# A change to a kernel

A Trainium2 kernel in raw Bass. Each change is traced through the code before it is run; then its result is given, and at the end why.

## The inputs

From the reference program:

~~~python
D_MODEL = 1024
BATCH = 1
SEQ = 512
DEPTH = 2
N_MIXERS = 2
N_HEADS = 16
HEAD_DIM = D_MODEL // N_HEADS
Q_BLOCK = 128
SGU_CHUNK = 128
SGU_WIDTH = 2 * D_MODEL
SGU_GROUPS = 16
SGU_GROUP_DIM = SGU_WIDTH // SGU_GROUPS
FFN_HIDDEN = ((8 * D_MODEL // 3 + 255) // 256) * 256
N_ATTN_LAYERS = (DEPTH + 1) // 2
N_SGU_LAYERS = DEPTH // 2
NORM_EPS = 1e-6
LN_EPS = 1e-5
kernel_name = "fox_gmlp_interleaved_hybrid"
_drawn_inputs = setup_inputs
def setup_inputs(seed: int = 0) -> dict:
    key = jax.random.key(seed)
    ks = jax.random.split(key, 20)
    f32 = jnp.float32
    D = D_MODEL
    def nrm(k, shape, fan_in):
        return jax.random.normal(k, shape, f32) * (fan_in ** -0.5)
    def gain(k, shape):
        return 1.0 + 0.05 * jax.random.normal(k, shape, f32)
    x = jax.random.normal(ks[0], (BATCH, SEQ, D), f32)
    mixer_norm_w = gain(ks[1], (DEPTH, D))
    attn_w_in = nrm(ks[2], (N_ATTN_LAYERS, D, 3 * D + N_HEADS), D)
    attn_b_f = jax.random.uniform(ks[3], (N_ATTN_LAYERS, N_HEADS), f32, 1.0, 6.0)
    attn_w_out = nrm(ks[4], (N_ATTN_LAYERS, D, D), D)
    sgu_w_in = nrm(ks[5], (N_SGU_LAYERS, D, 2 * SGU_WIDTH), D)
    sgu_ln_g = gain(ks[6], (N_SGU_LAYERS, SGU_WIDTH))
    sgu_ln_b = 0.02 * jax.random.normal(ks[7], (N_SGU_LAYERS, SGU_WIDTH), f32)
    sgu_w_s = nrm(ks[8], (N_SGU_LAYERS, SGU_GROUPS, SGU_CHUNK, SGU_CHUNK), SGU_CHUNK)
    sgu_b_s = 1.0 + 0.1 * jax.random.normal(ks[9], (N_SGU_LAYERS, SGU_GROUPS, SGU_CHUNK), f32)
    sgu_w_out = nrm(ks[10], (N_SGU_LAYERS, SGU_WIDTH, D), SGU_WIDTH)
    ffn_norm_w = gain(ks[11], (DEPTH, D))
    ffn_w_in = nrm(ks[12], (DEPTH, D, 2 * FFN_HIDDEN), D)
    ffn_w_out = nrm(ks[13], (DEPTH, FFN_HIDDEN, D), FFN_HIDDEN)
    final_norm_w = gain(ks[14], (D,))
    return {"x": x, "mixer_norm_w": mixer_norm_w, "attn_w_in": attn_w_in,
            "attn_b_f": attn_b_f, "attn_w_out": attn_w_out, "sgu_w_in": sgu_w_in,
            "sgu_ln_g": sgu_ln_g, "sgu_ln_b": sgu_ln_b, "sgu_w_s": sgu_w_s,
            "sgu_b_s": sgu_b_s, "sgu_w_out": sgu_w_out, "ffn_norm_w": ffn_norm_w,
            "ffn_w_in": ffn_w_in, "ffn_w_out": ffn_w_out, "final_norm_w": final_norm_w}
def setup_inputs(seed=0):
    import zlib
    import numpy as np
    out = dict(_drawn_inputs(seed))
    spreads = {}
    factors = {'sgu_ln_g': 3.29, 'sgu_ln_b': 8.0}
    for name, (base, spread) in spreads.items():
        noise = np.random.default_rng([zlib.crc32(name.encode()), seed]).standard_normal(out[name].shape)
        drawn = base * np.exp(spread * noise) if base else spread * noise
        out[name] = __import__('jax').numpy.asarray(drawn.astype(out[name].dtype))
    for name, factor in factors.items():
        out[name] = (out[name] * factor).astype(out[name].dtype)
    return out
~~~

## The kernel

This version passes the check below. Parts that the changes do not touch are left out, as marked.

~~~python
from contextlib import ExitStack
import concourse.bass as bass
from concourse import mybir
F32 = mybir.dt.float32
F32R = mybir.dt.float32r
ALU = mybir.AluOpType
ACT = mybir.ActivationFunctionType
P = 128
T = 512
D = 1024
KD = D // P
TT = T // P
H = 16
HD = D // H
PAIRS = H // 2
STEPS = 2 * TT
G = 16
GW = 2 * D
F = 2816
KF = F // P
KG = GW // P
CW = 256
KC = 8
NORM_EPS = 1e-6
LN_EPS = 1e-5
MASKED = 3.0e38
HALF = (slice(0, HD), slice(HD, P))
PHASES = [("v", 4, 8), ("qk", 8, 16), ("ao", 4, 8), ("in0", 22, 44), ("out0", 12, 8),
          ("sv", 8, 16), ("su", 8, 16), ("so", 8, 8), ("in1", 22, 44), ("out1", 12, 8)]
CHUNK0, TILE0 = {}, {}
_c = _t = 0
for _name, _chunks, _tiles in PHASES:
    CHUNK0[_name], TILE0[_name] = _c, _t
    _c += _chunks
    _t += _tiles
CHUNKS = _c
RES0 = {"ao": 0, "out0": 8, "so": 16, "out1": 24}
NORM_ROW = {0: 0, 1: 16, 2: 8, 3: 24}
class Count:
    def __init__(self, sem):
        self.sem, self.n, self.turn = sem, 0, 0
    def inc(self, ins):
        ins.then_inc(self.sem, 1)
        self.n += 1
        return self.now()
    def now(self):
        return self.turn + self.n
class Loop:
    def __init__(self, eng, first, end, own=()):
        self.eng, self.first, self.end, self.own = eng, first, end, own
    def __enter__(self):
        self.fori = self.eng.Fori(self.first, self.end)
        self.i = self.fori.__enter__()
        self.start = [c.n for c, _ in self.own]
        for c, rise in self.own:
            c.turn = (self.i - self.first) * rise
        return self.i
    def __exit__(self, *a):
        out = self.fori.__exit__(*a)
        for (c, rise), n in zip(self.own, self.start):
            assert a[0] is not None or c.n - n == rise, (c.sem, c.n - n, rise)
            c.n, c.turn = n + rise * (self.end - self.first), 0
        return out
def ge(eng, sem, value):
    if not isinstance(value, int) or value > 0:
        eng.wait_ge(sem, value)
def wait_tile(eng, e, first_done, pair, w_used, chunk):
    if e == 0:
        eng.wait_ge(first_done, pair + 1)
    else:
        eng.wait_ge(w_used, chunk + 1)
def trunk_kernel(nc, x, mixer_norm_w, attn_w_in, attn_b_f, attn_w_out, sgu_w_in, sgu_ln_g, sgu_ln_b,
                 sgu_w_s, sgu_b_s, sgu_w_out, ffn_norm_w, ffn_w_in, ffn_w_out, final_norm_w, out):
    ctx = ExitStack()
    with ctx:
        top = [32 + nc.sbuf_base]
        def at(name, shape, dt, offset):
            return nc.alloc_sbuf_tensor_at(name, shape, dt, offset=offset)
        def place(name, shape, dt=F32):
            size = 4
            for s in shape[1:]:
                size *= s
            t = at(name, shape, dt, top[0])
            top[0] += -(-size // 32) * 32
            return t
        def sem(name):
            return ctx.enter_context(nc.semaphore(name))
# ... lines 88 to 92 left out
        xl = place("xl", [P, KD, T], F32R)
        raw = place("raw", [P, 2, KC, CW])
        wh = place("wh", [P, 2, KC, CW], F32R)
        wl = place("wl", [P, 2, KC, CW], F32R)
        tmp = place("tmp", [P, 4, T])
        rms = place("rms", [P, T])
# ... lines 99 to 111 left out
        V = place("V", [P, TT, D])
# ... lines 113 to 126 left out
        S = place("S", [P, 2, T])
        E = place("E", [P, 2, T])
        ET = place("ET", [P, 2, T])
# ... lines 130 to 158 left out
        c_dram = nc.dram_tensor("c_scratch", (H, T), F32).ap()
        bank = [ctx.enter_context(nc.psum_tensor(f"bank{b}", [P, T], F32)) for b in range(8)]
# ... lines 161 to 209 left out
        et_ready = sem("et_ready")
        pv_done = sem("pv_done")
        o_ready = sem("o_ready")
        o_turned = sem("o_turned")
        oh_done = sem("oh_done")
        ol_done = sem("ol_done")
# ... lines 216 to 241 left out
        w_view = {
            "v": attn_w_in[0].rearrange("(k p) n -> p k n", p=P),
            "qk": attn_w_in[0].rearrange("(k p) n -> p k n", p=P),
            "ao": attn_w_out[0].rearrange("(k p) n -> p k n", p=P),
            "in0": ffn_w_in[0].rearrange("(k p) n -> p k n", p=P),
# ... lines 247 to 253 left out
        def apart(eng):
            eng.sem_inc(passed[eng.engine], 1)
        block = ctx.enter_context(nc.Block())
        @block.sync
        def _(sp):
            for t in range(TT):
                sp.dma_start(x_tok[:, t, :], x[0, t * P:(t + 1) * P, :]).then_inc(x_loaded[t], 16)
            def load(slot, n, parts):
                ge(sp, w_lo, n - 1)
                for dst, src in parts:
                    sp.dma_start(dst, src).then_inc(w_loaded[slot], 16)
            def whole(phase, slot, n, col, k0=0, ks=KC):
                h = ks // 2
                load(slot, n, [(raw[:, slot, 0:h, :], w_view[phase][:, k0:k0 + h, bass.ds(col, CW)]),
                               (raw[:, slot, h:ks, :], w_view[phase][:, k0 + h:k0 + ks, bass.ds(col, CW)])])
# ... lines 269 to 274 left out
            def load_qk(p, slot):
                w = w_view["qk"]
                load(slot, CHUNK0["qk"] + p, [(raw[:, slot, :, 0:P], w[:, :, bass.ds(p * P, P)]),
                                              (raw[:, slot, :, P:CW], w[:, :, bass.ds(p * P + D, P)])])
            def load_c(p, slot):
                ge(sp, s_shifted, STEPS * (p - 1))
                sp.dma_start(c_bc[:, slot, :, :], c_dram[bass.ds(p * 2, 2), :].partition_broadcast(P))\
                    .then_inc(c_loaded[slot], 16)
# ... lines 283 to 289 left out
            with Loop(sp, 0, PAIRS // 2 - 1) as i:
                for b in range(2):
                    load_qk(i * 2 + (b + 2), b)
                    load_c(i * 2 + (b + 2), b)
            def stream(phase, turns, body, first=0):
                with Loop(sp, first, turns) as i:
                    body(i, CHUNK0[phase])
            def columns(phase, col0=0):
                def body(i, n0):
                    for b in range(2):
                        whole(phase, b, i * 2 + (n0 + b), i * (2 * CW) + (col0 + b * CW))
                return body
            def ffn_in(phase):
                def body(i, n0):
                    for b in range(2):
                        whole(phase, b, i * 2 + (n0 + b), i * CW + b * F)
                return body
            def deep(phase, cuts):
                def body(i, n0):
                    n = 0
                    for b in range(2):
                        k0 = 0
                        for ks in cuts:
                            whole(phase, n % 2, i * (2 * len(cuts)) + (n0 + n), i * (2 * CW) + b * CW, k0, ks)
                            k0 += ks
                            n += 1
                return body
# ... lines 317 to 323 left out
            def load_ln(c, slot):
                ge(sp, gated, 2 * (c - 1))
                for dst, src in ((gbc, sgu_ln_g[0:1, bass.ds(c * CW, CW)]), (bbc, sgu_ln_b[0:1, bass.ds(c * CW, CW)]),
                                 (sbc, sgu_b_s.rearrange("l g t -> l (g t)")[:, bass.ds(c * CW, CW)])):
                    sp.dma_start(dst[:, slot, :], src.partition_broadcast(P)).then_inc(ln_loaded[slot], 16)
# ... lines 329 to 346 left out
        def _(pool):
# ... lines 348 to 359 left out
            def clear_sum(norm):
                ge(pool, summed, norm - 1)
                step.inc(nc.gpsimd.memset(sqsum[:, :], 0.0))
                pool.wait_ge(pool_step, step.now())
            def add_square(r, slot):
                pool.wait_ge(sq_done, r + 1)
                ge(pool, sq_added, r)
                nc.gpsimd.tensor_tensor(sqsum[:, :], sqsum[:, :], sq[:, slot, :], ALU.add).then_inc(sq_added, 1)
            def sum_pass(name, norm):
                clear_sum(norm)
                for b in range(2):
                    add_square(RES0[name] + b, b)
                with Loop(pool, 1, KD // 2) as i:
                    for b in range(2):
                        add_square(i * 2 + (RES0[name] + b), b)
            def ffn(layer):
                with Loop(pool, 0, KF // 2) as i:
                    for b in range(2):
                        pool.wait_ge(silu_done, i * 2 + (layer * KF + b + 1))
                        nc.gpsimd.tensor_tensor(tmp[:, b, :], tmp[:, b, :], rms[:, :], ALU.mult).then_inc(gr_done, 1)
# ... lines 380 to 385 left out
            def gains(c, slot):
                pool.wait_ge(vc_done, (c + 1) * TT)
                pool.wait_ge(ln_loaded[slot], c * 24 + (48 - 24 * slot))
                for g in range(2):
                    v = vt[:, bass.ds(c * 2 + g, 1), :, :].rearrange("p a t d -> p (a t) d")
                    gain = gbc[:, slot, g * P:(g + 1) * P].unsqueeze(1).broadcast_to([P, TT, P])
                    bias = bbc[:, slot, g * P:(g + 1) * P].unsqueeze(1).broadcast_to([P, TT, P])
                    step.inc(nc.gpsimd.tensor_tensor(v, v, gain, ALU.mult))
                    pool.wait_ge(pool_step, step.now())
                    apart(pool)
                    nc.gpsimd.tensor_tensor(v, v, bias, ALU.add).then_inc(vn_done, 1)
# ... lines 397 to 405 left out
        def _(act):
            def upper(slot, n, ks=KC, parts=1):
                for _ in upper_parts(slot, n, ks, parts):
                    pass
            def upper_parts(slot, n, ks=KC, parts=1):
                act.wait_ge(w_loaded[slot], n * 16 + (32 - 16 * slot))
                ge(act, w_used, n - 1)
                for q in range(parts):
                    k0, k1 = ks * q // parts, ks * (q + 1) // parts
                    ins = nc.scalar.activation(wh[:, slot, k0:k1, :], raw[:, slot, k0:k1, :], ACT.Copy)
                    if q == parts - 1:
                        ins.then_inc(w_hi, 1)
                    yield
            def residual(name, k, slot, norm):
                r = k + RES0[name]
                act.wait_ge(tile_free, k + (TILE0[name] + 1))
                if norm < 4:
                    w = nw[:, bass.ds(k + NORM_ROW[norm], 1)]
                    nc.scalar.activation(xh[:, bass.ds(k, 1), :].rearrange("p a t -> p (a t)"),
                                         xT[:, bass.ds(k, 1), :].rearrange("p a t -> p (a t)"),
                                         ACT.Copy, scale=w).then_inc(xh_done, 1)
                ge(act, sq_added, r - 1)
                apart(act)
                nc.scalar.activation(sq[:, slot, :], xT[:, bass.ds(k, 1), :].rearrange("p a t -> p (a t)"),
                                     ACT.Square).then_inc(sq_done, 1)
            def norm_root(norm):
                act.wait_ge(mean_done, norm + 1)
                nc.scalar.activation(cols[:, 0, :], cols[:, 1, :], ACT.Sqrt).then_inc(std_done, 1)
            def norm_rows(n):
                act.wait_ge(spread, n + 1)
                nc.scalar.activation(rms[:, :], ps_s[0][:, :], ACT.Copy).then_inc(rms_done, 1)
# ... lines 437 to 469 left out
            def exps(p, s, b):
                i, n = s % TT, (s % TT + 1) * P
                S0 = p * STEPS + s
                act.wait_ge(s_shifted, S0 + 1)
                ge(act, et_done, S0 - 1)
                nc.scalar.activation(E[:, s % 2, 0:n], S[:, s % 2, 0:n], ACT.Exp, bias=smin[:, s % 2:s % 2 + 1],
                                     scale=-1.0, accum_out=rsum[:, b, s:s + 1]).then_inc(e_done, 1)
            def copy_turned(p, s):
                n = (s % TT + 1) * P
                S0 = p * STEPS + s
                act.wait_ge(et_done, S0 + 1)
                ge(act, pv_done, S0 - 1)
                nc.scalar.activation(ET[:, s % 2, 0:n], ps_t[:, 0:n], ACT.Copy).then_inc(et_ready, 1)
            def out_upper(p):
                act.wait_ge(o_turned, p + 1)
                nc.scalar.activation(oh[:, bass.ds(p, 1), :].rearrange("p a t -> p (a t)"), ps_t[:, :], ACT.Copy)\
                    .then_inc(oh_done, 1)
            def queries_upper(p, b):
                act.wait_ge(tile_free, p * 2 + (TILE0["qk"] + 1))
                for a in range(2):
                    r = HALF[a]
                    ins = nc.scalar.activation(q_both[r, b, a, :], tmp[r, 0, :], ACT.Copy)
                ins.then_inc(qh_done, 1)
            def keys_upper(p, a, b):
                act.wait_ge(tile_free, p * 2 + (TILE0["qk"] + 2))
                for half in HALF:
                    ins = nc.scalar.activation(k_both[half, b, a, :], tmp[HALF[a], 1, :], ACT.Copy)
                ins.then_inc(kh_done, 1)
            def attend(p, b, first, last):
                split = upper_parts(b, p + (CHUNK0["qk"] + 2), KC, 3)
                for s in range(STEPS):
                    if s == 6 and not first:
                        out_upper(p - 1)
                    if s == STEPS - 1 and not last:
                        keys_upper(p + 1, 0, 1 - b)
                    exps(p, s, b)
                    if s >= 1:
                        copy_turned(p, s - 1)
                    elif not first:
                        copy_turned(p - 1, STEPS - 1)
                    next(split, None)
                    if s == 3 and not last:
                        queries_upper(p + 1, 1 - b)
                if not last:
                    keys_upper(p + 1, 1, 1 - b)
                if last:
                    copy_turned(p, STEPS - 1)
                    out_upper(p)
# ... lines 518 to 525 left out
            def residual_pass(name, norm, cuts):
                per = 2 * len(cuts)
                def half(i):
                    for n in range(per):
                        if n % len(cuts) == len(cuts) - 1:
                            if name == "ao":
                                upper(n % 2, i * per + (CHUNK0[name] + n + 2))
                            for e in range(2):
                                k = i * 4 + (n // len(cuts) * 2 + e)
                                residual(name, k, e, norm)
                        size = cuts[(n + 2) % len(cuts)] if n + 2 < per else KC
                        if name != "ao":
                            upper(n % 2, i * per + (CHUNK0[name] + n + 2), size)
# ... lines 539 to 567 left out
                    upper(b, i * 2 + (CHUNK0["sv"] + b + 2))
            norm_rows(2)
            act.wait_ge(var_ready, 1)
            nc.scalar.activation(cols[:, 0, :], lncol[:, :, 1], ACT.Sqrt, bias=eps[:, 1:2]).then_inc(lnstd_done, 1)
            with Loop(act, 0, 4) as i:
                for b in range(2):
                    for e in range(2):
                        act.wait_ge(tile_free, i * 4 + (TILE0["su"] + 2 * b + e + 1))
                        nc.scalar.activation(tmp[:, e, :], tmp[:, e, :], ACT.Gelu).then_inc(u_done, 1)
                    upper(b, i * 2 + (CHUNK0["su"] + b + 2))
                    for e in range(2):
                        act.wait_ge(gated, i * 4 + (2 * b + e + 1))
                        nc.scalar.activation(gh[:, bass.ds(i * 4 + (2 * b + e), 1), :].rearrange("p a t -> p (a t)"),
                                             tmp[:, 2 + e, :], ACT.Copy).then_inc(gh_done, 1)
            residual_pass("so", 3, (8, 8))
            ffn_in("in1", 1, 3)
            for n in range(12):
                if n == 11:
                    nc.scalar.activation(cols[0:1, 2, 0:1], eps[0:1, 2:3], ACT.Sqrt)
                if n % 3 == 2:
                    for e in range(2):
                        k = n // 3 * 2 + e
                        residual("out1", k, e, 4)
                if n + 2 < 12:
                    upper(n % 2, CHUNK0["out1"] + n + 2, 6 if n % 3 == 0 else KC)
                if n == 0:
                    act.wait_ge(w_used, CHUNK0["out1"])
                    act.dma_start(fw[:, :], final_norm_w.rearrange("(a d) -> a d", a=1).partition_broadcast(P))\
                        .then_inc(fw_loaded, 16)
            norm_root(4)
            act.wait_ge(r_done, 5)
            act.wait_ge(y_copied, KD)
            for t in (1, 3):
                nc.scalar.activation(y[:, t, :], y[:, t, :], ACT.Copy, scale=rcol[:, t:t + 1]).then_inc(y_scaled_act, 1)
        @block.vector
        def _(dve):
            step = Count(dve_step)
            def chained(ins):
                dve.wait_ge(dve_step, step.inc(ins))
            def tile_of(buf, k):
                return buf[:, bass.ds(k, 1), :].rearrange("p a t -> p (a t)")
            def lower_parts(slot, n, ks=KC, parts=1):
                dve.wait_ge(w_hi, n + 1)
                ge(dve, w_used, n - 1)
                for q in range(parts):
                    k0, k1 = ks * q // parts, ks * (q + 1) // parts
                    ins = nc.vector.tensor_tensor(wl[:, slot, k0:k1, :], raw[:, slot, k0:k1, :],
                                                  wh[:, slot, k0:k1, :].bitcast(F32), ALU.subtract)
                    if q == parts - 1:
                        ins.then_inc(w_lo, 1)
                    yield
            def lower(slot, n, ks=KC):
                for _ in lower_parts(slot, n, ks):
                    pass
            def input_lower(r, k, norm):
                dve.wait_ge(xh_done, r + (KD + 1))
                nc.vector.scalar_tensor_tensor(out=tile_of(xl, k), in0=tile_of(xT, k),
                                               scalar=nw[:, bass.ds(k + NORM_ROW[norm], 1)],
                                               in1=tile_of(xh, k).bitcast(F32), op0=ALU.mult,
                                               op1=ALU.subtract).then_inc(xl_done, 1)
            def newton(out_, mean, root, r, t):
                chained(nc.vector.reciprocal(r, root))
                chained(nc.vector.tensor_tensor(t, r, r, ALU.mult))
                chained(nc.vector.tensor_tensor(t, t, mean, ALU.mult))
                chained(nc.vector.tensor_scalar(t, t, -0.5, 1.5, ALU.mult, ALU.add))
                return nc.vector.tensor_tensor(out_, r, t, ALU.mult)
            def norm_scale(norm):
                if norm > 0:
                    dve.wait_ge(summed, norm)
                else:
                    dve.wait_ge(xsq_done, TT)
                ins = nc.vector.tensor_scalar(cols[:, 1, :], ps_s[1][:, 0:TT] if norm > 0 else xsq[:, :], 1.0 / D,
                                              NORM_EPS, ALU.mult, ALU.add)
                if norm == 4:
                    chained(ins)
                    dve.wait_ge(summed, 5)
                    ins = nc.vector.scalar_tensor_tensor(out=cols[:, 1, :], in0=ps_s[0][:, 0:TT], scalar=1.0 / D,
                                                         in1=cols[:, 1, :], op0=ALU.mult, op1=ALU.add)
                ins.then_inc(mean_done, 1)
                dve.wait_ge(std_done, norm + 1)
                newton(rcol[:, :], cols[:, 1, :], cols[:, 0, :], cols[:, 2, :], cols[:, 3, :]).then_inc(r_done, 1)
                dve.wait_ge(r_done, norm + 1)
            dve.wait_ge(consts, 6)
            dve.wait_ge(nw_turned, 1)
            nc.vector.tensor_copy(nw[:, :], bank[0][:, 0:32]).then_inc(nw_ready, 1)
            dve.wait_ge(nw_ready, 1)
            norm_scale(0)
            lower(0, 0)
            for k in range(KD):
                dve.wait_ge(xh_done, k + 1)
                if k == 0:
                    nc.vector.tensor_copy(xT[:, k, :], bank[k][:, :])
                nc.vector.scalar_tensor_tensor(out=xl[:, k, :], in0=bank[k][:, :], scalar=nw[:, k:k + 1],
                                               in1=xh[:, k, :].bitcast(F32), op0=ALU.mult,
                                               op1=ALU.subtract).then_inc(xl_done, 1)
            lower(1, 1)
            dve.wait_ge(wf_hi, 1)
            nc.vector.tensor_tensor(wfl[:, :, :], wf[:, :, :], wfh[:, :, :].bitcast(F32), ALU.subtract)\
                .then_inc(wf_lo, 1)
            def values(c, m):
                for t in range(TT):
                    if t % 2 == 0:
                        wait_tile(dve, t // 2, first_done, m // 2, w_used, c)
                    ins = nc.vector.tensor_scalar(V[:, t, c * CW:(c + 1) * CW],
                                                  dense[(m + t // 2) % 4][:, t % 2 * CW:(t % 2 + 1) * CW],
                                                  rcol[:, t:t + 1], None, ALU.mult)
                    if t % 2 == 1:
                        ins.then_inc(tile_free, 1)
            ones_row = ones[0:H, 0:1].broadcast_to([H, T])
            for c in range(4):
                values(c, TILE0["v"] + 2 * c)
                lower(c % 2, c + 2)
                if c == 1:
                    dve.wait_ge(f_done, 1)
                    dve.wait_ge(rms_done, 1)
                    chained(nc.vector.tensor_tensor(fz[:, :], ps_o[0:H, :], rms[0:H, :], ALU.mult))
                    chained(nc.vector.tensor_scalar(fz[:, :], fz[:, :], bf[:, 0:1], None, ALU.add))
                    nc.vector.scalar_tensor_tensor(out=fa[:, :], in0=fz[:, :], scalar=-1.0, in1=fz[:, :],
                                                   op0=ALU.mult, op1=ALU.max).then_inc(fz_done, 1)
                if c == 2:
                    dve.wait_ge(fe_done, 2)
                    chained(nc.vector.scalar_tensor_tensor(out=fz[:, :], in0=fz[:, :], scalar=0.0, in1=fa[:, :],
                                                           op0=ALU.min, op1=ALU.subtract))
                    nc.vector.tensor_tensor_scan(cT[:, :], ones_row, fz[:, :], 0.0, ALU.mult, ALU.add)\
                        .then_inc(c_ready, 1)
            def queries(p, b):
                dve.wait_ge(first_done, p + (TILE0["qk"] // 2 + 1))
                nc.vector.scalar_tensor_tensor(out=tmp[:, 0, :], in0=dense[2 * b][:, :], scalar=-(HD ** -0.5),
                                               in1=rms[:, :], op0=ALU.mult, op1=ALU.mult)\
                    .then_inc(tile_free, 1)
            def keys(p, b):
                dve.wait_ge(w_used, p + (CHUNK0["qk"] + 1))
                nc.vector.tensor_tensor(tmp[:, 1, :], dense[2 * b + 1][:, :], rms[:, :], ALU.mult)\
                    .then_inc(tile_free, 1)
            def queries_lower(p, b):
                dve.wait_ge(qh_done, p + 1)
                for a in range(2):
                    r, other = HALF[a], HALF[1 - a]
                    nc.vector.tensor_tensor(q_both[other, b, a, :], tmp[r, 0, :], q_both[r, b, a, :].bitcast(F32),
                                            ALU.subtract)
            def keys_lower(p, a, b):
                dve.wait_ge(kh_done, p * 2 + (a + 1))
                r = HALF[a]
                nc.vector.tensor_tensor(k_low[r, b, :], tmp[r, 1, :], k_both[r, b, a, :].bitcast(F32),
                                        ALU.subtract).then_inc(kl_done, 1)
            def shift(p, s, b):
                i, n = s % TT, (s % TT + 1) * P
                S0 = p * STEPS + s
                dve.wait_ge(s_done, S0 + 1)
                if s == 0:
                    dve.wait_ge(c_loaded[b], p * 8 + (16 - 8 * b))
                ge(dve, e_done, S0 - 1)
                apart(dve)
                nc.vector.tensor_tensor_reduce(S[:, s % 2, 0:n], ps_s[s % 2][:, 0:n], c_bc[:, b, s // TT, 0:n],
                                               1.0, 3.4e38, ALU.add, ALU.min, smin[:, s % 2:s % 2 + 1])\
                    .then_inc(s_shifted, 1)
            def normalised(p, a, b):
                dve.wait_ge(e_done, p * STEPS + (a + 1) * TT)
                chained(nc.vector.reciprocal(rinv[:, b, :], rsum[:, b, a * TT:(a + 1) * TT]))
                dve.wait_ge(pv_done, p * STEPS + (a + 1) * TT)
                nc.vector.tensor_tensor(o_tok[:, :, a * HD:(a + 1) * HD],
                                        ps_o[:, a * TT * HD:(a + 1) * TT * HD].rearrange("p (i d) -> p i d", d=HD),
                                        rinv[:, b, :].unsqueeze(2).broadcast_to([P, TT, HD]), ALU.mult)\
                    .then_inc(o_ready, 1)
            def out_lower(p):
                dve.wait_ge(oh_done, p + 1)
                nc.vector.tensor_tensor(tile_of(ol, p), ps_t[:, :], tile_of(oh, p).bitcast(F32), ALU.subtract)\
                    .then_inc(ol_done, 1)
            def attend(p, b, first, last):
                split = lower_parts(b, p + (CHUNK0["qk"] + 2), KC, TT)
                for s in range(STEPS):
                    if s == 6 and not first:
                        out_lower(p - 1)
                    shift(p, s, b)
                    if s == 2 and not first:
                        normalised(p - 1, 1, 1 - b)
                    if s == 3 and not last:
                        queries(p + 1, 1 - b)
                    if s == 6:
                        normalised(p, 0, b)
                    if s in (3, 4, 5, 7):
                        next(split)
                    if s == 4 and not last:
                        queries_lower(p + 1, 1 - b)
                    if s == 6 and not last:
                        keys(p + 1, 1 - b)
                if not last:
                    for a in range(2):
                        keys_lower(p + 1, a, 1 - b)
                else:
                    normalised(p, 1, b)
                    out_lower(p)
            queries(0, 0)
            keys(0, 0)
            queries_lower(0, 0)
            for a in range(2):
                keys_lower(0, a, 0)
            attend(0, 0, True, False)
            with Loop(dve, 0, PAIRS // 2 - 1, own=[(step, 4)]) as i:
                attend(i * 2 + 1, 1, False, False)
                attend(i * 2 + 2, 0, False, False)
            attend(PAIRS - 1, 1, False, True)
            def gained(name, k, e, bank_, pair, chunk):
                wait_tile(dve, e, first_done, pair + TILE0[name] // 2, w_used, chunk + CHUNK0[name])
                nc.vector.tensor_tensor(tile_of(xT, k), tile_of(xT, k), dense[bank_][:, :], ALU.add)\
                    .then_inc(tile_free, 1)
            def residual_pass(name, norm, cuts):
                per = 2 * len(cuts)
                with Loop(dve, 0, 2) as i:
                    for n in range(per):
                        if n % len(cuts) == len(cuts) - 1:
                            for e in range(2):
                                t = n // len(cuts) * 2 + e
                                gained(name, i * 4 + t, e, t, i * 2 + t // 2, i * per + n)
                                if name != "ao":
                                    input_lower(i * 4 + (t + RES0[name]), i * 4 + t, norm)
                        size = cuts[(n + 2) % len(cuts)] if n + 2 < per else KC
                        lower(n % 2, i * per + (CHUNK0[name] + n + 2), size)
                        if name == "ao":
                            for k in range(2 * n, 2 * n + 2):
                                input_lower(i * 4 + (k + RES0[name]), i * 4 + k, norm)
            def ffn_in(name, layer, norm):
                norm_scale(norm)
                dve.wait_ge(rms_done, norm + 1)
                with Loop(dve, 0, KF // 2) as j:
                    for e in range(2):
                        wait_tile(dve, e, first_done, j * 2 + TILE0[name] // 2, w_used, j * 2 + CHUNK0[name])
                        nc.vector.tensor_tensor(tmp[:, e, :], dense[e][:, :], rms[:, :], ALU.mult)\
                            .then_inc(tile_free, 1)
                    lower(0, j * 2 + (CHUNK0[name] + 2))
                    for e in range(2):
                        wait_tile(dve, e, first_done, j * 2 + (TILE0[name] // 2 + 1), w_used,
                                  j * 2 + (CHUNK0[name] + 1))
                        dve.wait_ge(gr_done, j * 2 + (layer * KF + e + 1))
                        nc.vector.tensor_tensor(tmp[:, 2 + e, :], dense[2 + e][:, :], tmp[:, e, :], ALU.mult)\
                            .then_inc(tile_free, 1)
                    for e in range(2):
                        dve.wait_ge(ah_done, j * 2 + (layer * KF + e + 1))
                        nc.vector.tensor_tensor(tile_of(al, j * 2 + e), tmp[:, 2 + e, :],
                                                tile_of(ah, j * 2 + e).bitcast(F32), ALU.subtract)\
                            .then_inc(al_done, 1)
                    lower(1, j * 2 + (CHUNK0[name] + 3))
            residual_pass("ao", 1, (8,))
            ffn_in("in0", 0, 1)
            residual_pass("out0", 2, (8, 8, 6))
            norm_scale(2)
            def gate_v(i, turned):
                for b in range(2):
                    for t in range(TT):
                        if t % 2 == 0:
                            wait_tile(dve, t // 2, first_done, i * 2 + (TILE0["sv"] // 2 + b), w_used,
                                      i * 2 + (CHUNK0["sv"] + b))
                        ins = nc.vector.tensor_scalar(
                            vt[:, bass.ds(i * 4 + 2 * b, 2), t, :],
                            dense[2 * b + t // 2][:, t % 2 * CW:(t % 2 + 1) * CW].rearrange("p (g d) -> p g d", d=P),
                            rcol[:, t:t + 1], None, ALU.mult)
                        if t % 2 == 1:
                            ins.then_inc(tile_free, 1)
                    for t in range(TT):
                        dve.wait_ge(vg_done, i * (2 * TT) + (b * TT + t + 1))
                        ins = nc.vector.bn_stats(stats[:, t, bass.ds(i * 2 + b, 1), :].rearrange("p a s -> p (a s)"),
                                                 vt[:, bass.ds(i * 4 + 2 * b, 2), t, :])
                    ins.then_inc(stats_done, 1)
                    lower(b, i * 2 + (CHUNK0["sv"] + b + 2))
                    if turned:
                        for q in range(2 * b, 2 * b + 2):
                            dve.wait_ge(ws_turned, q + 1)
                            nc.vector.tensor_copy(wsT[:, 4 * q:4 * q + 4, :],
                                                  bank[6 + q % 2].rearrange("p (g t) -> p g t", t=P))\
                                .then_inc(ws_ready, 1)
            with Loop(dve, 0, 3) as i:
                gate_v(i, False)
            gate_v(3, True)
            dve.wait_ge(stats_done, 8)
            for t in range(TT):
                ins = nc.vector.bn_aggr(lncol[:, t, :], stats[:, t, :, :].rearrange("p c s -> p (c s)"))
            ins.then_inc(var_ready, 1)
            dve.wait_ge(var_ready, 1)
            chained(nc.vector.tensor_scalar(cols[:, 1, :], lncol[:, :, 1], LN_EPS, None, ALU.add))
            dve.wait_ge(lnstd_done, 1)
            chained(newton(rstd[:, :], cols[:, 1, :], cols[:, 0, :], cols[:, 2, :], cols[:, 3, :]))
            def centred(c):
                for t in range(TT):
                    v = vt[:, bass.ds(c * 2, 2), t, :]
                    nc.vector.tensor_scalar(v, v, lncol[:, t, 0:1], rstd[:, t:t + 1], ALU.subtract, ALU.mult)\
                        .then_inc(vc_done, 1)
            def gate(c, b, ahead):
                for e in range(2):
                    wait_tile(dve, e, first_done, c + TILE0["su"] // 2, w_used, c + CHUNK0["su"])
                    nc.vector.tensor_tensor(tmp[:, e, :], dense[2 * b + e][:, :], rms[:, :], ALU.mult)\
                        .then_inc(tile_free, 1)
                if ahead:
                    centred(c + 1)
                lower(b, c + (CHUNK0["su"] + 2))
                dve.wait_ge(ln_loaded[b], c * 24 + (48 - 24 * b))
                ge(dve, gl_done, c * 2)
                for e in range(2):
                    dve.wait_ge(mixed, c * 2 + (e + 1))
                    t = tmp[:, 2 + e, :].rearrange("p (c t) -> p c t", t=P)
                    nc.vector.tensor_tensor(t, ps_s[e].rearrange("p (c t) -> p c t", t=P),
                                            sbc[:, b, e * P:(e + 1) * P].unsqueeze(1).broadcast_to([P, TT, P]),
                                            ALU.add).then_inc(mix_read, 1)
                for e in range(2):
                    dve.wait_ge(mix_read, c * 2 + (e + 1))
                    dve.wait_ge(u_done, c * 2 + (e + 1))
                    nc.vector.tensor_tensor(tmp[:, 2 + e, :], tmp[:, 2 + e, :], tmp[:, e, :], ALU.mult)\
                        .then_inc(gated, 1)
                for e in range(2):
                    dve.wait_ge(gh_done, c * 2 + (e + 1))
                    nc.vector.tensor_tensor(tile_of(gl, c * 2 + e), tmp[:, 2 + e, :],
                                            tile_of(gh, c * 2 + e).bitcast(F32), ALU.subtract).then_inc(gl_done, 1)
            centred(0)
            gate(0, 0, True)
            gate(1, 1, True)
            with Loop(dve, 1, 3) as i:
                gate(i * 2, 0, True)
                gate(i * 2 + 1, 1, True)
            gate(6, 0, True)
            gate(7, 1, False)
            residual_pass("so", 3, (8, 8))
            ffn_in("in1", 1, 3)
            def result(k):
                dve.wait_ge(y_turned, k + 1)
                nc.vector.tensor_tensor(y[:, :, k * P:(k + 1) * P], bank[4 + k % 4].rearrange("p (t d) -> p t d", d=P),
                                        fw[:, k * P:(k + 1) * P].unsqueeze(1).broadcast_to([P, TT, P]), ALU.mult)\
                    .then_inc(y_copied, 1)
            for n in range(12):
                if n % 3 == 2:
                    if n == 5:
                        dve.wait_ge(fw_loaded, 16)
                    if n > 2:
                        for e in range(2):
                            result(n // 3 * 2 - 2 + e)
                    for e in range(2):
                        k = n // 3 * 2 + e
                        gained("out1", k, e, k % 4, k // 2, n)
                if n + 2 < 12:
                    lower(n % 2, CHUNK0["out1"] + n + 2, 6 if n % 3 == 0 else KC)
            result(KD - 2)
            result(KD - 1)
            norm_scale(4)
# ... lines 909 to 913 left out
        def _(pe):
            def product(out_, a, b, start, stop):
                nc.tensor.matmul(out_, a[0], b[1], start=start, stop=False)
                nc.tensor.matmul(out_, a[1], b[0], start=False, stop=False)
                return nc.tensor.matmul(out_, a[0], b[0], start=False, stop=stop)
            def w(slot, k, c0, c1):
                return wh[:, slot, k, c0:c1], wl[:, slot, k, c0:c1]
            def by_features(m, b, slot, e, ks, hi, lo, k0=0, first=True, last=True, ready=None):
                if first:
                    ge(pe, tile_free, m - 3)
                for k in range(ks):
                    if ready is not None:
                        pe.wait_ge(ready[0], ready[1] + k0 + k + 1)
                    ins = product(dense[b][:, :], w(slot, k, e * P, (e + 1) * P), (hi[:, k0 + k, :], lo[:, k0 + k, :]),
                                  first and k == 0, last and k == ks - 1)
                if last and e == 0:
                    ins.then_inc(first_done, 1)
                return ins
            def by_tokens(m, b, slot, ready=None, second=None):
                for t in range(TT):
                    if second and t == 2:
                        pe.wait_ge(*second)
                    if t % 2 == 0:
                        ge(pe, tile_free, m + (t // 2 - 3))
                    for k in range(KD):
                        if ready is not None and t == 0:
                            pe.wait_ge(ready[0], ready[1] + k + 1)
                        ins = product(dense[b + t // 2][:, t % 2 * CW:(t % 2 + 1) * CW],
# ... lines 942 to 946 left out
            def chunk_ready(n):
                pe.wait_ge(w_lo, n + 1)
            def norm_sums(norm):
                pe.wait_ge(sq_added, KD * norm)
                for t in range(TT):
                    ins = nc.tensor.matmul(ps_s[1][:, t:t + 1], sqsum[:, t * P:(t + 1) * P], ones[:, 0:1],
                                           start=True, stop=True)
                ins.then_inc(summed, 1)
            def norm_spread(norm):
                pe.wait_ge(r_done, norm + 1)
                for t in range(TT):
                    ins = nc.tensor.matmul(ps_s[0][:, t * P:(t + 1) * P], rcol[:, t:t + 1].broadcast_to([P, P]),
                                           ident[:, :], start=True, stop=True)
                ins.then_inc(spread, 1)
# ... lines 961 to 984 left out
            def qk_part(p, b, part):
                e, q = part // TT, part % TT
                m = p * 2 + (TILE0["qk"] + e)
                if part == 0:
                    chunk_ready(p + CHUNK0["qk"])
                if q == 0:
                    ge(pe, tile_free, m - 3)
                for k in range(2 * q, 2 * q + 2):
                    ins = product(dense[2 * b + e][:, :], w(b, k, e * P, (e + 1) * P), (xh[:, k, :], xl[:, k, :]),
                                  k == 0, k == KD - 1)
                if q == TT - 1:
                    ins.then_inc((first_done, w_used)[e], 1)
            def scores(p, s, b):
                a, i, n = s // TT, s % TT, (s % TT + 1) * P
                S0 = p * STEPS + s
                if i == 0:
                    pe.wait_ge(kl_done, p * 2 + (a + 1))
                ge(pe, s_shifted, S0 - 1)
                r = slice(a * HD, (a + 1) * HD)
                nc.tensor.matmul(ps_s[s % 2][:, 0:n], q_both[:, b, a, i * P:(i + 1) * P], k_both[:, b, a, 0:n],
# ... lines 1005 to 1009 left out
            def turn(p, s, after_out=False):
                S0 = p * STEPS + s
                pe.wait_ge(e_done, S0 + 1)
                if after_out:
                    pe.wait_ge(ol_done, p)
                ge(pe, et_ready, S0)
                for j in range(s % TT + 1):
                    ins = nc.tensor.transpose(ps_t[:, j * P:(j + 1) * P], E[:, s % 2, j * P:(j + 1) * P], ident[:, :])
                ins.then_inc(et_done, 1)
            def weigh(p, s):
                a, i = s // TT, s % TT
                S0 = p * STEPS + s
                pe.wait_ge(et_ready, S0 + 1)
                ge(pe, o_ready, p * 2 + a)
                for j in range(i + 1):
                    ins = nc.tensor.matmul(ps_o[:, s * HD:(s + 1) * HD], ET[:, s % 2, j * P:(j + 1) * P],
                                           V[:, j, bass.ds(p * P + a * HD, HD)], start=(j == 0), stop=(j == i))
                ins.then_inc(pv_done, 1)
            def turn_out(p, S1):
                pe.wait_ge(o_ready, p * 2 + 2)
                pe.wait_ge(et_ready, S1)
                for t in range(TT):
                    ins = nc.tensor.transpose(ps_t[:, t * P:(t + 1) * P], o_tok[:, t, :], ident[:, :])
                ins.then_inc(o_turned, 1)
            def attend(p, b, first, last):
                for s in range(STEPS):
                    if s >= 3:
                        weigh(p, s - 3)
                    elif not first:
                        weigh(p - 1, s + STEPS - 3)
                    if s == 0 and not last:
                        qk_part(p + 1, 1 - b, 0)
                    if s == 6 and not first:
                        turn_out(p - 1, p * STEPS + 5)
                    scores(p, s, b)
                    if not last and s < STEPS - 1:
                        qk_part(p + 1, 1 - b, s + 1)
                    elif last and s < STEPS - 1:
                        out_part(0, 2 * s, 2 * s + 2)
                    if s >= 1:
                        turn(p, s - 1, s == 6 and not first)
                    elif not first:
                        turn(p - 1, STEPS - 1)
            def out_part(c, first, end):
                n = CHUNK0["ao"] + c
                for u in range(first, end):
                    k, e = u // 2, u % 2
                    if u == 0:
                        chunk_ready(n)
                    if k == 0:
                        ge(pe, tile_free, TILE0["ao"] + 2 * c + e - 3)
                    pe.wait_ge(ol_done, k + 1)
                    ins = product(dense[2 * c + e][:, :], w(c, k, e * P, (e + 1) * P), (oh[:, k, :], ol[:, k, :]),
# ... lines 1063 to 1083 left out
            def residual_pass(name, cuts, hi, lo, ready, i, after_first=None):
                per = 2 * len(cuts)
                n = 0
                for b in range(2):
                    k0 = 0
                    for q, ks in enumerate(cuts):
# ... lines 1090 to 1093 left out
                        ins.then_inc(w_used, 1)
                        if n == 0 and after_first:
                            after_first()
                        k0 += ks
                        n += 1
            def ffn_in_chunk(name, j, half, ready=None, between=None):
                chunk_ready(j * 2 + (CHUNK0[name] + half))
                for e in range(2):
                    if e == 1 and between:
                        between()
                    ins = by_features(j * 4 + (TILE0[name] + 2 * half + e), 2 * half + e, half, e, KC, xh, xl,
                                      ready=ready if e == 0 else None)
                ins.then_inc(w_used, 1)
            def ffn_in(name, norm):
                ffn_in_chunk(name, 0, 0, (xl_done, KD * norm), lambda: norm_sums(norm))
                norm_spread(norm)
                ffn_in_chunk(name, 0, 1)
                with Loop(pe, 1, KF // 2) as j:
                    ffn_in_chunk(name, j, 0)
                    ffn_in_chunk(name, j, 1)
# ... lines 1114 to 1117 left out
            def gate_v(c, b, ready=None):
                chunk_ready(c + CHUNK0["sv"])
                by_tokens(c * 2 + TILE0["sv"], 2 * b, b, ready).then_inc(w_used, 1)
# ... lines 1121 to 1128 left out
            for c in (6, 7):
                gate_v(c, c - 6)
                for q in range(2 * (c - 6), 2 * (c - 6) + 2):
                    ge(pe, ws_ready, q - 1)
                    for g in range(4):
                        ins = nc.tensor.transpose(bank[6 + q % 2][:, g * P:(g + 1) * P], ws[:, 4 * q + g, :],
                                                  ident[:, :])
                    ins.then_inc(ws_turned, 1)
            def gate_u(c, b):
                chunk_ready(c + CHUNK0["su"])
                for e in range(2):
                    ins = by_features(c * 2 + (TILE0["su"] + e), 2 * b + e, b, e, KC, xh, xl)
                ins.then_inc(w_used, 1)
            def mix(c):
                for e in range(2):
                    pe.wait_ge(vn_done, c * 2 + (e + 1))
                    ge(pe, mix_read, c * 2 + (e - 1))
                    for t in range(TT):
                        ins = nc.tensor.matmul(ps_s[e][:, t * P:(t + 1) * P], vt[:, c * 2 + e, t, :],
                                               wsT[:, c * 2 + e, :], start=True, stop=True)
                    ins.then_inc(mixed, 1)
# ... lines 1150 to 1157 left out
            def turn_back(k):
                pe.wait_ge(tile_free, TILE0["out1"] + k + 1)
                ge(pe, y_copied, k - 3)
                for t in range(TT):
                    ins = nc.tensor.transpose(bank[4 + k % 4][:, t * P:(t + 1) * P], xT[:, k, t * P:(t + 1) * P],
                                              ident[:, :])
                ins.then_inc(y_turned, 1)
            for i in range(2):
                for b in range(2):
                    k0 = 0
                    for q, ks in enumerate((8, 8, 6)):
                        n = 6 * i + 3 * b + q
                        chunk_ready(CHUNK0["out1"] + n)
                        for e in range(2):
# ... lines 1172 to 1174 left out
                            if e == 1:
                                ins.then_inc(w_used, 1)
                            if q == 1 and 4 * i + 2 * b >= 2:
                                turn_back(4 * i + 2 * b - 2 + e)
                        k0 += ks
# ... lines 1180 to 1189 left out
_INPUTS = ["x", "mixer_norm_w", "attn_w_in", "attn_b_f", "attn_w_out", "sgu_w_in", "sgu_ln_g", "sgu_ln_b",
           "sgu_w_s", "sgu_b_s", "sgu_w_out", "ffn_norm_w", "ffn_w_in", "ffn_w_out", "final_norm_w"]
def kernel(**inputs):
# ... lines 1193 to 1197 left out
    for name in _INPUTS:
        a = np.ascontiguousarray(inputs[name])
        arrays[f"in_{name}"] = a
        args.append(nc.dram_tensor(f"in_{name}", a.shape, mybir.dt.from_np(a.dtype), kind="ExternalInput").ap())
    shape = arrays["in_x"].shape
    args.append(nc.dram_tensor("trunk_out", shape, F32, kind="ExternalOutput").ap())
# ... lines 1204 to 1207 left out
~~~

## The check

Each version is built for the chip and then run in the instruction-level simulator with its race detector on. The run must end, and the outputs must be finite and agree with the reference within bounds. A version can fail by a data race, a semaphore race, a deadlock, NaN or inf, wrong values, a read of memory that it has not written, or a refusal by the build. The simulator fills memory that was never written with NaN and refuses most reads of bytes that still belong to an earlier tile.

## Change 1, to the kernel above

~~~diff
--- before.py
+++ after.py
@@ -734,18 +734,18 @@
                 nc.vector.tensor_tensor(tile_of(ol, p), ps_t[:, :], tile_of(oh, p).bitcast(F32), ALU.subtract)\
                     .then_inc(ol_done, 1)
             def attend(p, b, first, last):
-                split = lower_parts(b, p + (CHUNK0["qk"] + 2), KC, TT)
+                split = lower_parts(b, p + (CHUNK0["qk"] + 2), KC, 3)
                 for s in range(STEPS):
-                    if s == 6 and not first:
-                        out_lower(p - 1)
+                    if s == 6:
+                        normalised(p, 0, b)
+                        if not first:
+                            out_lower(p - 1)
                     shift(p, s, b)
                     if s == 2 and not first:
                         normalised(p - 1, 1, 1 - b)
                     if s == 3 and not last:
                         queries(p + 1, 1 - b)
-                    if s == 6:
-                        normalised(p, 0, b)
-                    if s in (3, 4, 5, 7):
+                    if s in (3, 4, 5):
                         next(split)
                     if s == 4 and not last:
                         queries_lower(p + 1, 1 - b)
~~~

### Trace

1. The diff, hunk by hunk.
   - `split = lower_parts(..., KC, 3)`: four parts become three. It touches `raw`, `wh` and `wl` in slot b, and `w_hi`, `w_used` and `w_lo`.
   - At s == 6, `normalised(p, 0, b)` moves ahead of `out_lower(p - 1)` and `shift(p, 6, b)`. It touches `rsum`, `rinv`, `ps_o`, `o_tok`, `e_done`, `pv_done`, `o_ready` and `dve_step`.
   - `out_lower(p - 1)` now follows it. It touches `ps_t`, `oh`, `ol`, `oh_done` and `ol_done`.
   - `next(split)` now runs at s = 3, 4, 5 and no longer at 7.

2. Does the three-part split cover the whole chunk? With ks = 8 the bounds `ks * q // parts` give 0:2, 2:5 and 5:8. The third `next` runs q = 2, and `ins.then_inc(w_lo, 1)` executes before that yield. There are three nexts and one increment per attend, so the count is unchanged.

3. Can the earlier `w_lo` mislead a reader, or `wl` be overwritten too soon? The waits `w_hi, n + 1` and `w_used, n - 1` still run at s = 3, before part 0. For p = 1, n = CHUNK0+3, so w_used reaches CHUNK0+2 once chunks CHUNK0 and CHUNK0+1 are used; slot 1's previous chunk is CHUNK0+1. On ACT, `upper_parts` with 3 parts advances at s = 0, 1, 2 and needs no later vector work. Sync refills `raw` after w_lo reaches the value for the last part of that slot. The slot stays ordered.

4. Does the moved `normalised` deadlock? Take p = 1, b = 1, s = 6. It waits `e_done` 12 and `pv_done` 12. The latter comes from `weigh(1, 3)`, first on the tensor queue at s = 6.
   - That weigh needs et_ready 12, from `copy_turned(1, 3)`, which ACT issues at s = 4 after `exps(1, 4)`.
   - exps(1, 4) needs s_shifted 13, from `shift(1, 4)`, already issued.
   - The weigh's `ge(pe, o_ready, p * 2 + a)` asks for 2, given by `normalised(0, 1, 0)` at s = 2.
   
   All of these precede the new position, so there is no cycle.

5. Do `out_lower(0)` and later work still progress? It waits oh_done 1, from ACT's `out_upper(0)`, which waits o_turned 1, from `turn_out(0, 13)`. That needs o_ready 2 (present) and et_ready 13, from `copy_turned(1, 4)` at ACT s = 5. `shift(1, 5)` has already been issued, so exps(1, 5) can run. The chain ends, and `turn(1, 5, True)` gets its ol_done 1.

6. Is `ps_o` safe around the moved read? `normalised(1, 0, 1)` reads columns 0:256 after pv_done 12. The next writer is `weigh(1, 4)` at s = 7, which waits o_ready 3, the increment of this very read. The bank is not shared at that time. The two `chained` calls in the loop body (one in each of two normalised calls per attend) still total 4 rises per trip, matching `own=[(step, 4)]`.

7. Who still reads `o_tok` when it is rewritten? `normalised` writes `o_tok[:, :, a * HD:(a + 1) * HD]`, with no slot index on p or b. `turn_out(p - 1)` reads `o_tok[:, t, :]`, all 128 columns, for t = 0..3. At p = 1 the vector write covers columns 0:64, which hold pair 0's first head.
   - Before the change, `out_lower(0)` stood first and its `dve.wait_ge(oh_done, p + 1)` asked for 1. That passed only after out_upper(0), hence after `o_turned` 1, hence after the transposes had read o_tok.
   - After the change, that wait follows the write.

8. Does another wait order the read before the write? The write's own waits are e_done 12 and pv_done 12. On PE, s = 6 issues `weigh(p, s - 3)` and only then `turn_out`, so pv_done 12 completes ahead of the transposes. The latest earlier vector waits are s_done 14 from `scores(1, 5)`, issued at PE s = 5, and e_done 12. Neither follows turn_out. The transposes wait only for o_ready 2 and et_ready 13, neither of which concerns the new write. No path links the two accesses in the required direction. The left-out part of `scores` is issued before turn_out for s = 5, so it cannot supply one.

9. How often? At p = 0 no turn_out is pending. At p = 1, in the first loop trip, the pair is exposed. p = 4 repeats it with pv_done 36 against `turn_out(3, 37)`, and the last attend (p = 7) does so with pv_done 60. If the write lands early, pair p-1's first head receives pair p's values, which would be finite but wrong.

10. Weighing: the split, the PSUM order and progress all hold. The unordered write of `o_tok` against the tensor engine's transposes exists on every schedule from p = 1. The race detector should report it before output values are compared. The forecast is a data race on `o_tok`.

Verdict before the run: it fails with a data race (chance of passing: 3 in 100).

### Result

The version failed with a data race.

~~~text
RaceCondition: Single-core race (core 0)
WRITE(o_tok_85) without proper synchronization with prior op READ(o_tok_85) which is PE instruction #687, but this WRITE is only synchronized with PE instructions through #686.
Prior Instruction I-4594 :  PE Matmult wait:S[et_ready]>=R[PE_tmp_4573] out=[dt.float32@bank6_set:[[512, 128], [1, 128]]] in=[dt.float32@ident_59_set:[[128, 128], [1, 128]], dt.float32@o_tok_85_set:[[512, 128], [1, 128]]] start_tensor_calc=True stop_tensor_calc=True is_transpose=True tile_size=(128, 128) tile_position=(0, 0) 
Current Instruction I-2353 : DVE TensorTensor wait:S[pv_done]>=R[DVE_tmp_2311] out=[dt.float32@o_tok_85_set:[[512, 128], [128, 4], [1, 64]]] in=[dt.float32@bank7_set:[[512, 128], [1, 256]], dt.float32@rinv_93_set+4:[[8, 128], [1, 4], [0, 64]]] op=AluOpType.mult  update:S[o_ready]++1
~~~

## Trying a fix

Steps 7 and 8 found it: I-2353, the `o_tok` write waiting on `pv_done`, is ordered only through PE #686, while I-4594, #687, is a `turn_out` transpose. The repair must put the wait on `oh_done` before that write; swapping the two moved calls does so.

~~~diff
--- before.py
+++ after.py
@@ -738,7 +738,7 @@
                 for s in range(STEPS):
                     if s == 6:
-                        normalised(p, 0, b)
                         if not first:
                             out_lower(p - 1)
+                        normalised(p, 0, b)
                     shift(p, s, b)
                     if s == 2 and not first:
~~~

`out_lower(p - 1)` waits for `oh_done`, hence for `o_turned` and all four transposes, before the vector queue reaches the `o_tok` write. Both calls still precede `shift(p, 6, b)`; `out_upper` precedes `exps(p, 6, b)`, and `weigh(p, 3)` precedes `turn_out`, so neither wait needs that shift. Counts and the three-part split stay unchanged. The remaining risk is a second race that the first report hid, perhaps around the earlier `w_lo`. Chance of passing: 93 in 100.

The patched version passed the check.

The run passed, so ordering the `o_tok` write behind `out_lower(p - 1)` cures the race in the simulator; the patched version was not run on a chip. The split into three and the place of both calls before `shift(p, 6, b)` stay. Given up is `normalised(p, 0, b)` ahead of `out_lower(p - 1)`: its write now follows that call's `oh_done` wait too. The split was not tested alone. The repair did not have to go through `oh_done`: a vector wait for `o_turned` to reach p ahead of the write would also put the write after the four transposes.

## Why change 1 failed

The rule comes from the code and the message: a rewrite of the single-copy `o_tok` needs a wait that completes after its last reader. In the kernel before the change the wait on `oh_done`, which implies `o_turned`, stood ahead of the write; change 1 put the write first.

A chip is exposed too: the Trainium skill's architecture page says engines run in parallel, ordered only by semaphores. The transposes also wait for `et_ready` 13 at p = 1, which the write does not need. Actual corruption: not run.

The trace in hindsight. The forecast was right, by the real cause, which steps 7 and 8 decided. Recounted, and holding: parts 0:2, 2:5, 5:8; `pv_done` 12, 36 and 60; `et_ready` 13 and 37; `o_ready` 2 and 3; four `dve_step` rises per trip. The two `chained` calls that step 6 places in the loop body are those of one attend; a trip has two attends, hence the four. Step 8 mentions the left-out part of `scores` but rests on its place in issue order. The patched version keeps the three-part split and both calls ahead of `shift(p, 6, b)`, but puts `out_lower(p - 1)` first again. Its pass bears out steps 2 and 3 in the simulator, and the progress argued in steps 4 and 5 for the restored order of the two calls. For the chip nothing was run.

To carry over. When a block is moved ahead of another on the same queue, list the waits it used to inherit from that neighbour, and check for each buffer it reads or writes that its own waits, or earlier ones on the same queue, still place it after the last conflicting access on any other engine.
